# A change to a kernel

A Trainium2 kernel in raw Bass. Each change is traced through the code before it is run; then its result is given, and at the end why.

## The inputs

From the reference program:

~~~python
D_MODEL = 1024
BATCH = 1
SEQ = 256
DEPTH = 1
N_META = 16
BLOCK = 128
PAD_FRONT = BLOCK - N_META
HEAD_DIM = 64
FOX_HEADS = 8
SWA_Q_HEADS = 8
SWA_KV_HEADS = 2
WINDOW = 128
N_BUCKETS = 32
MAX_DISTANCE = 128
D_FF = 2816
EPS = 1e-6
NEG = -1e30
FORGET_BIAS_INIT = 2.0
FOX_W = FOX_HEADS * HEAD_DIM
SWA_QW = SWA_Q_HEADS * HEAD_DIM
SWA_KVW = SWA_KV_HEADS * HEAD_DIM
D_IN = 3 * FOX_W + FOX_HEADS + SWA_QW + 2 * SWA_KVW + 2 * D_MODEL
CHUNK = 64
CONV_CH = D_MODEL // 2
CONV_WIDTH = 31
RET_HEADS = 8
RET_DV = (D_MODEL // 2) // RET_HEADS
RET_DK = RET_DV // 2
D_MIX = CONV_CH + RET_HEADS * RET_DV
N_MEM = 256
XATTN_HEADS = 4
XATTN_HEAD_DIM = D_MODEL // XATTN_HEADS
D_FF_2 = 4 * D_MODEL
ROPE_BASE = 10000.0
IN_SPLITS = (CONV_CH, CONV_CH, RET_HEADS * RET_DK, RET_HEADS * RET_DK, RET_HEADS * RET_DV, RET_HEADS * RET_DV)
D_IN_2 = sum(IN_SPLITS)
_drawn_inputs = setup_inputs
def setup_inputs(seed=0):
    out = dict(first_inputs(seed))
    for name, value in second_inputs(seed + 1).items():
        if name != "x":
            out[name + "_2"] = value
    return out
def setup_inputs(seed=0):
    import zlib
    import numpy as np
    out = dict(_drawn_inputs(seed))
    spreads = {}
    factors = {'forget_bias': 2.85,
     'swa_q_norm': 4.727,
     'swa_k_norm': 5.326,
     'swa_sinks': 8.0,
     'norm_mix_w_2': 3.348,
     'conv_b_2': 3.731,
     'conv_ln_w_2': 6.958,
     'conv_ln_b_2': 7.993,
     'ret_gn_w_2': 8.0,
     'norm_xattn_w_2': 8.0,
     'norm_mem_w_2': 8.0,
     'norm_mlp_w_2': 12.037}
    for name, (base, spread) in spreads.items():
        noise = np.random.default_rng([zlib.crc32(name.encode()), seed]).standard_normal(out[name].shape)
        drawn = base * np.exp(spread * noise) if base else spread * noise
        out[name] = __import__('jax').numpy.asarray(drawn.astype(out[name].dtype))
    for name, factor in factors.items():
        out[name] = (out[name] * factor).astype(out[name].dtype)
    return out
~~~

## The kernel

This version passes the check below. Parts that the changes do not touch are left out, as marked.

~~~python
from contextlib import ExitStack
import numpy as np
import concourse.bass as bass
from concourse import mybir
F32 = mybir.dt.float32
F32R = mybir.dt.float32r
I32 = mybir.dt.int32
ALU = mybir.AluOpType
ACT = mybir.ActivationFunctionType
AX = mybir.AxisListType
P = 128
D = 1024
KT = D // P
HALF = KT // 2
NX = 256
# ... lines 16 to 23 left out
HEADS = 8
HD = 64
# ... lines 26 to 28 left out
BUCKETS = 32
CONV = 512
TAPS = 31
# ... lines 32 to 46 left out
V_FOXQ, V_FOXK, V_SWAQ, V_SWAK, V_FBIAS, V_FREQ, V_CONVB, V_LNW, V_LNB, V_GNW, V_SINK = (
# ... lines 48 to 52 left out
SEL_TOP = 2 * BATCH - 2 + HD
SEL_BIAS, SEL_LOW, SEL_SCALE, SEL_ROW = (SEL_TOP + P + n for n in range(4))
SEL_COLS = SEL_ROW + 2 * BATCH
REL_X = 384
REL_M = 272
REL_COPIES = 32
# ... lines 59 to 68 left out
def build(nc, io):
# ... lines 70 to 74 left out
        at = c if like is None else like
        assert at not in plain
        return c + 1 - (len(plain) if at > plain[0] else 0)
    ctx = ExitStack()
    with ctx:
        def sem(name):
            return ctx.enter_context(nc.semaphore(name))
        top = [((nc.sbuf_base + 63) // 64) * 64]
        def place(name, shape, dt=F32, at=None):
            size = int(np.prod(shape[1:])) * 4
            size = (size + 31) // 32 * 32
            where = top[0] if at is None else at[0]
            t = nc.alloc_sbuf_tensor_at(name, shape, dt, offset=where)
            if at is None:
                top[0] += size
            else:
                at[0] += size
                assert at[0] <= nc.sbuf_usable_end, (name, at[0])
            return t
# ... lines 94 to 96 left out
        x2 = place("x2", [P, KT, 2, W2], F32R)
        res = place("res", [P, KT, W2])
        ones = place("ones", [P, P])
# ... lines 100 to 105 stand in the diff
        convw = place("convw", [P, 4 * TAPS])
        epsc = place("epsc", [P, 2])
        rstd = place("rstd", [P, W2])
# ... lines 109 to 120 left out
        at = [area]
        hid2 = place("hid2", [P, 2 * F2T * NX], F32R, at)
        at = [area]
        sq8 = place("sq8", [P, KT, W2], F32, at)
        at = [area]
# ... lines 126 to 130 left out
        vm = place("vm", [HD + META, 640], F32, at)
# ... lines 132 to 143 left out
        at = [work_at]
# ... lines 145 to 147 left out
        at = [hd_at]
        qk_root = place("qk_root", [P, SEG], F32, at)
        qk_inv = place("qk_inv", [P, SEG], F32, at)
        at = [gate_at]
# ... lines 152 to 159 left out
        onehot = place("onehot", [BUCKETS + 1, REL_X + REL_M], F32, at)
# ... lines 161 to 163 left out
        at = [area]
# ... lines 165 to 172 left out
        v2_at = at[0]
        v2 = place("v2", [P, 2, 512], F32, at)
        rg = place("rg", [P, 4, NX], F32, at)
# ... lines 176 to 182 stand in the diff
        col_root = place("col_root", [P, 3, 4], F32, at)
        col_inv = place("col_inv", [P, 3, 4], F32, at)
        msq = place("msq", [P, 2, NX], F32, at)
        decay_at = at[0]
        decay = place("decay", [P, HEADS, 384], F32, at)
        at = [glu_at]
        qx = place("qx", [P, KT, NX], F32, at)
        at = [v2_at]
        vmem = place("vmem", [P, 2, D], F32, at)
        at = [decay_at]
# ... lines 193 to 195 left out
        at = [area + 2 * F2T * NX * 4]
# ... lines 197 to 201 left out
        ps = [ctx.enter_context(nc.psum_tensor(f"bank{i}", [P, 512], F32)) for i in range(8)]
# ... lines 203 to 205 left out
        rel_wide = nc.dram_tensor("rel_copies", (REL_COPIES, HEADS, REL_X + REL_M), F32, kind="Internal")
# ... lines 207 to 222 left out
        const_in, pos_in = sem("const_in"), sem("pos_in")
# ... lines 224 to 242 left out
        cb_sig, glu_done, conv_step = sem("cb_sig"), sem("glu_done"), sem("conv_step")
        rot_mm, rot_step, rg_done = sem("rot_mm"), sem("rot_step"), sem("rg_done")
        m_scaled, m_hi, m_lo, m_sq, m_stat, m_sd, m_inv, m_bc, m_r = (
# ... lines 246 to 253 stand in the diff
        c_hi, c_lo = sem("c_hi"), sem("c_lo")
        xv_tr, xv_copied = sem("xv_tr"), sem("xv_copied")
        xs_s, xs_max, xs_neg, xs_exp, xs_inv, xs_norm, xs_tr, xs_pt, xs_pv, xo_hi, xo_lo = (
# ... lines 257 to 286 left out
        def split_hi(act, c0, per, i, j):
# ... lines 288 to 296 left out
            nc.scalar.activation(whi[:, s, 0:tiles * P], raw[:, s, 0:tiles * P], ACT.Copy).then_inc(w_hi, 1)
# ... lines 298 to 329 left out
        def token_sums(out, src, toks, cols, start, stop):
            n = cols.shape[-1]
            for b, tok in enumerate(toks):
                mm = nc.tensor.matmul(out[:, b * n:(b + 1) * n], src[:, tok:tok + P], cols, start=start and b == 0,
                                      stop=stop and b == len(toks) - 1)
            return mm
# ... lines 336 to 339 left out
        def blocks(width):
            return (0, P, SEG) if width == T else (0, P)
        one_col = ones[:, 0:1]
        head_cols = same[:, :].rearrange("p (h d) -> p h d", h=2)[:, :, 0]
# ... lines 344 to 347 left out
        def pe_stat(pe, n, full):
# ... lines 349 to 351 left out
            token_sums(STAT, sqsum, blocks(T if full else NX), one_col, True, True).then_inc(stat_mm, 1)
        def pe_norm(pe, n, full):
# ... lines 354 to 356 left out
            spread(STAT[:, P:], inv, blocks(T if full else NX)).then_inc(norm_bc, 1)
# ... lines 358 to 368 left out
        def act_x(n, m, full):
            nc.scalar.activation(x_tile(0, m, full), res_tile(m, full), ACT.Copy, scale=gain(n, m)).then_inc(x_hi, 1)
        def act_square(n, m, full, par):
            dst = sqsum if isinstance(m, int) and m == 0 else sq[:, par, :]
            nc.scalar.activation(flat_or_two(dst, full), res_tile(m, full), ACT.Square).then_inc(sq_ready, 1)
        def dve_square(dve, n, m, full, par):
# ... lines 375 to 380 left out
            nc.vector.tensor_tensor(sqsum[:, 0:width], sqsum[:, 0:width], sq[:, par, 0:width], ALU.add).then_inc(sq_added, 1)
# ... lines 382 to 385 left out
        def act_norm(act, n, full):
# ... lines 387 to 389 left out
            nc.scalar.activation(root[:, 0:nb], STAT[:, 0:nb], ACT.Sqrt, bias=epsc[:, 0:1],
                                 scale=1.0 / D).then_inc(norm_sd, 1)
# ... lines 392 to 533 left out
        def act_residual(act, name, n, full, cpm, prep=True):
# ... lines 535 to 537 left out
            def body(i, edge):
                for j in range(per):
                    split_hi(act, c0, per, i, j + LEAD)
                    if j % cpm == cpm - 1:
# ... lines 542 to 544 left out
                        if n == N_FINAL:
                            k = mpb * i + m
                            nc.scalar.activation(two(og[:, k, :]), res_tile(k, False), ACT.Copy,
                                                 scale=gain(n, k)).then_inc(og_set, 1)
            bodies(act, counts[name], per, body)
        def dve_residual(dve, name, n, full, cpm, scale, prep=True):
# ... lines 551 to 701 left out
        def pe_scores(pe, p):
# ... lines 703 to 710 left out
            for tok, lo, n in ((0, 0, SEG), (P, SEG, T)):
                for half in range(2):
                    b = HD * half
                    mm = nc.tensor.matmul(ps[4 + half][:, lo:lo + n], qn[b:b + HD, p, tok:tok + P],
                                          kn[b:b + HD, kt, 0:n], start=True, stop=True)
            mm.then_inc(at_s, 1)
        turn_banks = (ps[6], ps[3])
        def pe_turn(pe, p):
# ... lines 719 to 723 left out
            for half, bank in enumerate(turn_banks):
                for n, lo in enumerate((0, SEG, 2 * SEG)):
                    nc.tensor.transpose(bank[:, n * P:(n + 1) * P], att[:, half, lo:lo + P], ident[:, :])
                nc.tensor.transpose(bank[:, 3 * P:4 * P], attm[:, half, :], ident[:, :]).then_inc(at_tr, 1)
        def pe_values(pe, p):
# ... lines 729 to 734 left out
            halves = [(b, slice(col + b, col + b + HD)) for b in (0, HD)]
            for half, (b, own) in enumerate(halves):
                nc.tensor.matmul(ps[7][b:b + HD, 0:NX], v0[:, own], pts[:, half, 0:NX], start=True, stop=False)
            for half, (b, own) in enumerate(halves):
                nc.tensor.matmul(ps[7][b:b + HD, P:NX], v1[:, own], pts[:, half, NX:NX + P], start=False, stop=False)
            for b, own in halves:
                mm = nc.tensor.matmul(ps[7][b:b + HD, 0:NX], vm[b:b + META, own], pts[b:b + META, :, 3 * P:4 * P],
# ... lines 742 to 766 left out
        def act_turned(act, p):
            for half, bank in enumerate(turn_banks):
                act.wait_ge(at_tr, 2 * p + half + 1)
                if p:
                    act.wait_ge(at_pv, p)
                nc.scalar.activation(pts[:, half, :], bank[:, :], ACT.Copy).then_inc(at_pt, 1)
# ... lines 773 to 779 stand in the diff
                nc.scalar.activation(qk_pair[:, :], sel[:, 0:1].to_broadcast([P, W2]), ACT.Copy,
                                     scale=0.0).then_inc(qk_const, 1)
            if q == 1:
                act.wait_ge(acc_free, mg + 1)
                nc.scalar.activation(fabs[:, :], fa[:, :], ACT.Abs,
                                     bias=vecs[0:HEADS, V_FBIAS:V_FBIAS + 1]).then_inc(f_act, 1)
                act.wait_ge(f_act, 1)
                nc.scalar.activation(fexp[:, :], fabs[:, :], ACT.Exp, scale=-1.0).then_inc(f_act, 1)
                act.wait_ge(f_act, 2)
                nc.scalar.activation(flog[:, :], fexp[:, :], ACT.Ln, bias=ones[0:HEADS, 0:1]).then_inc(f_act, 1)
            if 3 <= q < 3 + QKT:
                t = q - 3
                dst, width, _ = qk_tile(t)
# ... lines 793 to 795 left out
                nc.scalar.activation(sq[:, t % 2, 0:width], dst, ACT.Square).then_inc(qk_sq, 1)
            if q in SQRT_AT:
                b = SQRT_AT.index(q)
                n = batch_width(b)
                bias = (epsc[:, 0:1], epsc[:, 1:2], sel[:, SEL_BIAS:SEL_BIAS + 1])[b]
                scale = (1.0 / HD, 1.0, sel[:, SEL_SCALE:SEL_SCALE + 1])[b]
# ... lines 802 to 804 left out
                nc.scalar.activation(qk_root[:, 0:n], ps[7][:, 0:n], ACT.Sqrt, bias=bias, scale=scale).then_inc(qk_sd, 1)
            if q - 1 in SQRT_AT:
# ... lines 807 to 811 left out
                nc.scalar.activation(qk_hi[:, 0:n], qk_inv[:, 0:n], ACT.Copy).then_inc(qk_hi_set, 1)
            if q == 7:
                act.wait_ge(rel_mm, 1)
                nc.scalar.activation(relrow[:, 0:REL_X], ps[4][0:HEADS, 0:REL_X], ACT.Copy).then_inc(rel_row, 1)
                nc.scalar.activation(relrow[:, REL_X:], ps[5][0:HEADS, 0:REL_M], ACT.Copy).then_inc(rel_row, 1)
            if V_FIRST + 2 <= q <= GATES + 1:
# ... lines 818 to 820 left out
                nc.scalar.activation(v0[:, col], v_bank(t)[:, 0:P], ACT.Copy).then_inc(v_copied, 1)
                for b, at_col in ((0, P), (HD, 3 * P)):
                    nc.scalar.activation(vm[b:b + META, t * P + b:t * P + b + HD],
                                         v_bank(t)[b:b + META, at_col + b:at_col + b + HD], ACT.Copy).then_inc(v_copied, 1)
                nc.scalar.activation(v1[:, col], v_bank(t)[:, 2 * P:3 * P], ACT.Copy).then_inc(v_copied, 1)
        def act_softmax(act, u):
# ... lines 827 to 832 left out
            nc.scalar.activation(a[:, 0:SEG], a[:, 0:SEG], ACT.Exp, bias=neg[:, 0:1],
                                 accum_out=total[:, 0:1]).then_inc(at_exp, 1)
            if u >= 8:
                h = head(u)
                nc.scalar.activation(small[:, 12 + 2 * half:14 + 2 * half], neg, ACT.Exp,
                                     bias=vecs[:, V_SINK + h:V_SINK + h + 1]).then_inc(at_exp, 1)
            nc.scalar.activation(a[:, SEG:SEG + T], a[:, SEG:SEG + T], ACT.Exp, bias=neg[:, 1:2],
# ... lines 840 to 842 left out
        def act_heads_out(act, t):
            act.wait_ge(at_pv, t + 1)
            nc.scalar.activation(oy2[:, t, 0, :], ps[7][:, 0:NX], ACT.Copy).then_inc(o_hi, 1)
# ... lines 846 to 879 left out
        def dve_qk_norm(dve, q):
            if q in SQRT_AT:
# ... lines 882 to 886 left out
                nc.vector.reciprocal(qk_inv[:, 0:n], qk_root[:, 0:n]).then_inc(qk_inv_set, 1)
            if q - 1 in SQRT_AT:
# ... lines 889 to 895 left out
                for half, at_col, own in ((0, 0, slice(0, n)), (1, SEG, slice(n - P, n))):
                    rows = slice(half * HD, (half + 1) * HD)
                    nc.vector.scalar_tensor_tensor(qk_pair[rows, at_col:at_col + own.stop - own.start], qk_hi[rows, own],
                                                   sel[rows, SEL_LOW:SEL_LOW + 1], qk_inv[rows, own], ALU.mult,
                                                   ALU.add).then_inc(qk_r, 1)
            for t in NORMED.get(q, ()):
                dst, width, col = qk_tile(t)
# ... lines 903 to 908 left out
        def dve_mix_read(dve, q):
# ... lines 910 to 913 left out
            elif q <= QKT:
                dst, width, _ = qk_tile(q - 1)
# ... lines 916 to 948 left out
        def dve_scores(dve, u):
# ... lines 950 to 952 left out
            if u < 8:
# ... lines 954 to 958 left out
                nc.vector.scalar_tensor_tensor(bm[:, 0:SEG], ckb[:, h, 0:SEG], cq[:, h:h + 1], mask[:, 0:SEG],
                                               ALU.add, ALU.add).then_inc(at_bias, 1)
                nc.vector.scalar_tensor_tensor(bm[:, SEG:], ckb[:, h, :], cq[:, HEADS + h:HEADS + h + 1],
                                               mask[:, SEG:], ALU.add, ALU.add).then_inc(at_bias, 1)
# ... lines 963 to 977 left out
        def dve_probs(dve, p):
            total, inverse = small[:, 8:12], small[:, 16:20]
            dve.wait_ge(at_exp, exps(2 * p + 1))
            if p >= 4:
                nc.vector.tensor_tensor(total, total, small[:, 12:16], ALU.add).then_inc(at_sum, 1)
                dve.wait_ge(at_sum, p - 3)
            nc.vector.reciprocal(inverse, total).then_inc(at_inv, 1)
# ... lines 985 to 1004 left out
        def act_branch(act):
            for m in range(KT):
# ... lines 1007 to 1012 left out
                nc.scalar.activation(oy2[:, 8 + m, 0, :], hd[:, 0:NX], ACT.Copy).then_inc(y_hi, 1)
        def dve_branch(dve):
# ... lines 1015 to 1017 left out
            for m in range(KT):
# ... lines 1019 to 1022 left out
                for br, dst in enumerate((tg, tu)):
                    nc.vector.tensor_tensor(dst[:, 0:NX], ps[banks[bg + 2 * m + br]][:, 0:NX], gate[:, 2 * m + br, :],
# ... lines 1025 to 1028 left out
                nc.vector.tensor_tensor(hd[:, 0:NX], tg[:, 0:NX], tu[:, 0:NX], ALU.add).then_inc(y_step, 1)
# ... lines 1030 to 1046 left out
        def pe_mixb(pe):
            for q in range(STEPS):
# ... lines 1049 to 1068 left out
                if MEM0 < q <= MEM0 + KT:
                    e = q - MEM0 - 1
                    pe.wait_ge(m_sq, e + 1)
                    token_sums(ps[5], msq[:, e % 2, :], blocks(NX), one_col, e == 0, e == KT - 1).then_inc(m_stat, 1)
                if q == 15:
                    pe.wait_ge(m_inv, 1)
                    pe.wait_ge(rot_step, 12)
                    spread(ps[7], col_inv[:, 0, :], blocks(NX)).then_inc(m_bc, 1)
                if 9 <= q < 13:
# ... lines 1078 to 1081 left out
                    nc.tensor.matmul(ps[6 + e % 2][:, 0:NX], swap[:, :], qr[:, e, :], start=True, stop=True).then_inc(rot_mm, 1)
                if RV < q <= RV + 4:
                    t = q - 1 - RV
                    pe.wait_ge(acc_free, sgrp + q)
                    if t:
# ... lines 1087 to 1094 stand in the diff
                if q == LN0 + 1:
                    pe.wait_ge(conv_step, 4 * TAPS)
                    pe.wait_ge(ra_dec, HEADS)
                    for t in range(4):
                        mm = nc.tensor.matmul(ps[4][:, 0:NX], ones[:, :], cy[:, t, :], start=t == 0, stop=t == 3)
                    mm.then_inc(ln_mu, 1)
                if q == LN0 + 2:
                    for t in range(4):
                        pe.wait_ge(ln_sq, t + 1)
                        mm = token_sums(ps[5], csq[:, t, :], blocks(NX), one_col, t == 0, t == 3)
                    mm.then_inc(ln_var, 1)
                if q == LN0 + 3:
                    pe.wait_ge(ln_r, 1)
                    spread(ps[5][:, P:], col_inv[:, 2, :], blocks(NX)).then_inc(ln_bc, 1)
        def pe_retention(pe, r):
# ... lines 1110 to 1124 left out
            if r % 2 == 0 and 0 <= r // 2 - 1 < HEADS // 2:
                u = r // 2 - 1
                pe.wait_ge(ra_dec, 2 * u + 2)
                pe.wait_ge(rv_copied, u + 1)
                if u == 0:
                    pe.wait_ge(rot_step, 8)
                else:
                    pe.wait_ge(ry_copied, u)
                for part, (queries, lo) in enumerate(((slice(0, NX), 0), (slice(P, NX), NX))):
                    for half in range(2):
                        b, h = HD * half, 2 * u + half
                        n = queries.stop - queries.start
# ... lines 1137 to 1168 stand in the diff
                if q == 0:
                    act_norm(act, N_MIXB, False)
                if q == 1:
                    act.wait_ge(angle_step, ANGLE_STEPS)
                    nc.scalar.activation(sinv[:, :], angle[:, :], ACT.Sin).then_inc(cs_act, 1)
                    nc.scalar.activation(cosv[:, :], angle[:, :], ACT.Sin, scale=0.5).then_inc(cs_act, 1)
                if MEM0 <= q < MEM0 + KT:
# ... lines 1176 to 1180 left out
                    nc.scalar.activation(msq[:, e % 2, :], mem[:, e, :], ACT.Square).then_inc(m_sq, 1)
                    act.wait_ge(m_sq, e + 1)
                    nc.scalar.activation(mem[:, e, :], mem[:, e, :], ACT.Copy, scale=gain(N_MEM, e)).then_inc(m_scaled, 1)
# ... lines 1184 to 1186 left out
                if q == MEM0 + KT + 1:
                    act.wait_ge(m_stat, KT)
                    nc.scalar.activation(col_root[:, 0, 0:2], ps[5][:, 0:2], ACT.Sqrt, bias=epsc[:, 0:1],
                                         scale=1.0 / D).then_inc(m_sd, 1)
                if q == 15:
                    act.wait_ge(m_bc, 1)
                    nc.scalar.activation(memr[:, :], ps[7][:, 0:NX], ACT.Copy).then_inc(m_r, 1)
                if RV + 2 <= q < RV + 6:
                    t = q - 2 - RV
                    act.wait_ge(rv_tr, t + 1)
                    nc.scalar.activation(v2[:, :, t * P:(t + 1) * P], two(ps[3][:, NX:512]), ACT.Copy).then_inc(rv_copied, 1)
                if 17 <= q < 21:
                    act.wait_ge(acc_free, sgrp + q)
                    src = tg if q % 2 else tu
                    nc.scalar.activation(rg[:, q - 17, :], src[:, 0:NX], ACT.Silu).then_inc(rg_done, 1)
                if q >= RET0:
                    act_retention(act, q - RET0)
                if q == LN0 + 2:
                    for t in range(4):
                        act.wait_ge(ln_cen, t + 1)
                        nc.scalar.activation(csq[:, t, :], cy[:, t, :], ACT.Square).then_inc(ln_sq, 1)
                if q == LN0 + 3:
                    act.wait_ge(ln_var, 1)
                    nc.scalar.activation(col_root[:, 2, 0:2], ps[5][:, 0:2], ACT.Sqrt, bias=epsc[:, 0:1],
                                         scale=1.0 / CONV).then_inc(ln_sd, 1)
            act_conv_out(act)
        def act_conv_out(act):
            for t in range(4):
                act.wait_ge(ln_n, t + 1)
                nc.scalar.activation(cy[:, t, :], cy[:, t, :], ACT.Silu,
                                     bias=vecs[:, V_LNB + t:V_LNB + t + 1]).then_inc(ln_z, 1)
            for t in range(4):
# ... lines 1219 to 1247 stand in the diff
                src = glu[:, t, j:j + NX]
                w = convw[:, t * TAPS + j:t * TAPS + j + 1]
                if j == 0:
                    dve.wait_ge(glu_done, t + 1)
                    nc.vector.tensor_scalar(cy[:, t, :], src, w, vecs[:, V_CONVB + t:V_CONVB + t + 1], ALU.mult,
                                            ALU.add).then_inc(conv_step, 1)
                else:
                    dve.wait_ge(conv_step, n - 1)
                    nc.vector.scalar_tensor_tensor(cy[:, t, :], src, w, cy[:, t, :], ALU.mult, ALU.add).then_inc(conv_step, 1)
        def dve_mixb(dve):
            for q in range(STEPS):
# ... lines 1259 to 1261 left out
                if q == 3:
# ... lines 1263 to 1265 left out
                    nc.vector.tensor_scalar(cosv[:, :], cosv[:, :], -2.0, 1.0, ALU.mult, ALU.add).then_inc(cs_dve, 1)
                dve_mixb_read(dve, q)
                if 10 <= q < 14:
# ... lines 1269 to 1276 left out
                    nc.vector.tensor_tensor(qr[:, e, :], qr[:, e, :], hd[:, 0:NX], ALU.add).then_inc(rot_step, 1)
                if q == 14:
                    dve.wait_ge(m_sd, 1)
                    nc.vector.reciprocal(col_inv[:, 0, 0:2], col_root[:, 0, 0:2]).then_inc(m_inv, 1)
                if q == LN0 + 3:
                    dve.wait_ge(ln_sd, 1)
                    nc.vector.reciprocal(col_inv[:, 2, 0:2], col_root[:, 2, 0:2]).then_inc(ln_r, 1)
# ... lines 1284 to 1289 left out
                if q == LN0 + 1:
                    dve.wait_ge(ln_mu, 1)
                    for t in range(4):
                        nc.vector.scalar_tensor_tensor(cy[:, t, :], ps[4][:, 0:NX], -1.0 / CONV, cy[:, t, :], ALU.mult,
                                                       ALU.add).then_inc(ln_cen, 1)
            dve.wait_ge(ln_bc, 1)
            for t in range(4):
                nc.vector.scalar_tensor_tensor(cy[:, t, :], cy[:, t, :], vecs[:, V_LNW + t:V_LNW + t + 1],
# ... lines 1298 to 1301 left out
        def dve_mixb_read(dve, q):
# ... lines 1303 to 1306 left out
            elif q < 20:
                dst = tu if q % 2 else tg
# ... lines 1309 to 1316 left out
                nc.vector.tensor_tensor(dst[:, 0:NX], out, rstd[:, 0:NX], ALU.mult).then_inc(acc_free, 1)
# ... lines 1318 to 1322 left out
            else:
                if q == 20:
                    dve.wait_ge(m_r, 1)
                nc.vector.tensor_tensor(km[:, q - 20, :], out, memr[:, :], ALU.mult).then_inc(acc_free, 1)
        def dve_retention(dve, r):
            if r % 2 == 1 and r // 2 < HEADS // 2:
# ... lines 1329 to 1331 left out
                else:
                    dve.wait_ge(ry_mm, u)
                dve.wait_ge(ra_mm, u + 1)
# ... lines 1335 to 1361 stand in the diff
                nc.vector.tensor_tensor(oz2[:, t, 1, :], zt[:, t % 2, :], oz2[:, t, 0, :], ALU.subtract).then_inc(z_lo, 1)
        qc, qg = first["xq"]
        XSTEPS = counts["xq"] + counts["memv"]
        def pe_xattn(pe):
            rhs = x_rhs("packed")
            for m in range(XSTEPS + 2):
# ... lines 1368 to 1381 left out
                if KT < m <= XSTEPS:
# ... lines 1383 to 1386 left out
                    src = tu if e % 2 else tg
                    for tt in range(2):
                        mm = nc.tensor.transpose(ps[3][:, tt * P:(tt + 1) * P], src[:, tt * P:(tt + 1) * P], ident[:, :])
# ... lines 1390 to 1408 left out
        def pe_xturn(pe, h):
# ... lines 1410 to 1413 left out
            for t in range(2):
                for qt in range(2):
                    mm = nc.tensor.transpose(ps[6][:, t * NX + qt * P:t * NX + (qt + 1) * P],
                                             p[:, qt * NX + t * P:qt * NX + (t + 1) * P], ident[:, :])
# ... lines 1418 to 1429 left out
        def act_xattn(act):
            for m in range(XSTEPS + 3):
# ... lines 1432 to 1435 left out
                if m < KT:
                    nc.scalar.activation(mem2[:, m, 0, :], mem[:, m, :], ACT.Copy).then_inc(m_hi, 1)
                if m % 2 == 1 and 0 <= (m - 3) // 2 < XHEADS:
                    act_xexp(act, (m - 3) // 2)
                if KT + 2 <= m < XSTEPS + 2:
                    e = m - 2 - KT
                    act.wait_ge(xv_tr, e + 1)
                    nc.scalar.activation(vmem[:, :, e * P:(e + 1) * P], two(ps[3][:, 0:NX]), ACT.Copy).then_inc(xv_copied, 1)
# ... lines 1444 to 1454 left out
        def act_xcopy(act, h):
# ... lines 1456 to 1458 left out
            nc.scalar.activation(xpt[:, h % 2, :], ps[6][:, :], ACT.Copy).then_inc(xs_pt, 1)
        def act_xout(act, h):
            act.wait_ge(xs_pv, h + 1)
            nc.scalar.activation(oz2[:, 2 * h:2 * h + 2, 0, :], two(ps[7][:, :]), ACT.Copy).then_inc(xo_hi, 1)
        def dve_xattn(dve):
            for m in range(XSTEPS + 3):
# ... lines 1465 to 1467 left out
                if m < XSTEPS:
# ... lines 1469 to 1472 left out
                    else:
# ... lines 1474 to 1476 left out
                        dst = tu if e % 2 else tg
                        nc.vector.tensor_tensor(dst[:, 0:NX], out, memr[:, :], ALU.mult).then_inc(acc_free, 1)
# ... lines 1479 to 1495 left out
        def dve_xprobs(dve, h):
            s = xsmall[:, h, :]
            dve.wait_ge(xs_exp, 2 * h + 2)
            nc.vector.reciprocal(s[:, 6:8], s[:, 4:6]).then_inc(xs_inv, 1)
# ... lines 1500 to 1522 left out
        def act_up(act):
            def body(i, edge):
                for j in range(4):
# ... lines 1526 to 1529 left out
                    nc.scalar.activation(hid(0, 4 * i + j, NX), hd[:, 0:NX], ACT.Copy).then_inc(up_hhi, 1)
# ... lines 1531 to 1557 left out
        block = ctx.enter_context(nc.Block())
        @block.sync
# ... lines 1560 to 1595 left out
        @block.gpsimd
        def _(pool):
            nc.gpsimd.memset(ones[:, :], 1.0).then_inc(ones_set, 1)
            nc.gpsimd.memset(epsc[:, 0:1], EPS).then_inc(ones_set, 1)
            nc.gpsimd.memset(epsc[:, 1:2], HD * EPS).then_inc(ones_set, 1)
            for arrived in res_in:
# ... lines 1602 to 1608 stand in the diff
            def done(ins):
                step[0] += 1
                ins.then_inc(angle_step, 1)
# ... lines 1612 to 1615 left out
            done(nc.gpsimd.tensor_scalar(angle[:, :], posf[:, :], vecs[:, V_FREQ:V_FREQ + 1], None, ALU.mult))
            magic = 1.5 * 2.0 ** 23
            for period, bits in ((512 * np.pi, 10), (2 * np.pi, 15)):
                done(nc.gpsimd.tensor_scalar(turns[:, :], angle[:, :], float(1.0 / period), magic, ALU.mult, ALU.add))
                done(nc.gpsimd.tensor_scalar(turns[:, :], turns[:, :], -magic, None, ALU.add))
                rest = float(period)
                for p in range(3):
                    scale = 2.0 ** (np.floor(np.log2(abs(rest))) + 1 - bits)
                    piece = float(np.floor(rest / scale) * scale) if p < 2 else rest
# ... lines 1625 to 1633 left out
            pool.dma_start(onehot[:, :], io["onehot"]).then_inc(rel_const, 16)
# ... lines 1635 to 1659 left out
            for quarter in range(P // REL_COPIES):
                pool.wait_ge(pe_done, mc + REL_CHUNKS[quarter])
                rows = rel[quarter * REL_COPIES:(quarter + 1) * REL_COPIES, :, :]
                for col, n, start in ((0, P, 127), (SEG, P, 255), (P, META, REL_X + 127), (SEG + P, META, REL_X + 255)):
                    src = bass.AP(rel_wide, start - quarter * REL_COPIES, [
                        [HEADS * rel_row_size - 1, REL_COPIES], [rel_row_size, HEADS], [1, n]])
                    pool.dma_start(rows[:, :, col:col + n], src).then_inc(rel_in, 16)
# ... lines 1667 to 1669 left out
            pool.dma_start(decay[:, :, :], io["decay"]).then_inc(decay_in, 16)
        @block.scalar
        def _(act):
# ... lines 1673 to 1675 left out
            def first_hi(part):
                c, a, b = W_PARTS[part]
                act.wait_ge(part_in[part], 16)
                nc.scalar.activation(whi[:, c, a * P:b * P], raw[:, c, a * P:b * P],
                                     ACT.Copy).then_inc(part_hi[part][0], 1)
            def first_squares(a):
                nc.scalar.activation(sq8[:, a:a + HALF, 0:T], res[:, a:a + HALF, 0:T], ACT.Square).then_inc(sq_ready, 1)
# ... lines 1683 to 1709 left out
        @block.vector
        def _(dve):
# ... lines 1712 to 1728 left out
            nc.vector.tensor_tensor(sq8[:, 0:4, 0:T], sq8[:, 0:4, 0:T], sq8[:, 4:8, 0:T], ALU.add).then_inc(sq_added, 1)
            dve.wait_ge(sq_added, 1)
            nc.vector.tensor_tensor(sq8[:, 0:2, 0:T], sq8[:, 0:2, 0:T], sq8[:, 2:4, 0:T], ALU.add).then_inc(sq_added, 1)
            dve.wait_ge(sq_added, 2)
            nc.vector.tensor_tensor(sqsum[:, 0:T], sq8[:, 0, 0:T], sq8[:, 1, 0:T], ALU.add).then_inc(sq_added, 1)
            dve_ff_in(dve, "f1in", N_F1, T)
            dve_residual(dve, "f1out", N_MIX, True, 2, 0.5)
            dve_mix(dve)
            dve_branch(dve)
            dve_residual(dve, "wo", N_F2, False, 1, 1.0)
# ... lines 1739 to 1745 stand in the diff
            dve_residual(dve, "xo", N_MLP, False, 1, 1.0)
            dve_up(dve)
            dve_residual(dve, "down", N_FINAL, False, 4, 1.0, prep=False)
# ... lines 1749 to 1755 left out
        @block.tensor
        def _(pe):
            pe.wait_ge(ones_set, 3)
            for _ in range(WARM):
# ... lines 1760 to 1766 stand in the diff
                        lambda k: pe.wait_ge(y_lo, k + 1), late=1)
            pe_ff_in(pe, "f2in", N_F2, NX)
            pe_residual(pe, "f2out", 2, NX, ffn_rhs[NX], lambda k: pe.wait_ge(ffs["f2"]["hlo"], k + 1))
# ... lines 1770 to 1779 left out
def shape_constants():
    eye = np.eye(P, dtype=np.float32)
    block = np.kron(np.eye(2), np.ones((HD, HD))).astype(np.float32)
    sel, row = np.zeros((P, SEL_COLS), np.float32), np.arange(P)
    for h in range(2):
        for copy in range(2):
            sel[h * HD:(h + 1) * HD, SEL_TOP + copy * HD // 2 + h] = 1.0
    sel[:, SEL_SCALE] = np.where(row % (HD // 2) < 2, 1.0 / HD, 1.0)
    sel[:, SEL_BIAS] = np.where(row % (HD // 2) < 2, EPS, HD * EPS)
    sel[:, SEL_LOW] = np.where(row % HD < HD // 2, 0.0, -1.0)
    sel[:, SEL_ROW:] = row[:, None] % (HD // 2) == np.arange(2 * BATCH)
    half = RDK // 2
    swap = np.zeros((P, P), np.float32)
    for h in range(P // RDK):
        for i in range(half):
            swap[h * RDK + half + i, h * RDK + i] = -1.0
            swap[h * RDK + i, h * RDK + half + i] = 1.0
    freq = np.float32(10000.0) ** (-np.arange(half, dtype=np.float32) / np.float32(half))
    freq = np.tile(freq, P // half).astype(np.float32).reshape(P, 1)
# ... lines 1799 to 1802 left out
    onehot = np.zeros((BUCKETS + 1, REL_X + REL_M), np.float32)
    for v in range(REL_X):
        d = 255 - v
        onehot[bucket(d) if 0 <= d < WINDOW else BUCKETS, v] = 1.0
    for v in range(REL_M):
        onehot[bucket(271 - v), REL_X + v] = 1.0
    log_g = np.log1p(-np.exp2(-5.0 - np.arange(HEADS)))
    j, i = np.arange(P)[:, None], np.arange(NX)[None, :]
# ... lines 1811 to 1817 stand in the diff
    a = w.reshape(k // P // tiles, tiles, P, m // P, P).transpose(3, 0, 2, 1, 4)
    return a.reshape(-1, P, tiles * P)
def kernel(**inputs):
# ... lines 1821 to 1825 left out
        return np.stack([strips(x), strips(y)], axis=1).reshape(-1, P, KT * P)
# ... lines 1827 to 1838 left out
    order = np.concatenate([np.arange(HD) + HD * h for t in range(4) for h in (t, t + 4)])
# ... lines 1840 to 1843 left out
    ca, cb, rq, rk, rv, rg = np.split(w, np.cumsum([512, 512, 256, 256, 512]), axis=1)
    arrays["w_mixb"] = np.concatenate([turns(cb, ca)] + [strips(x) for x in (rq, rk, rv, rg)])
# ... lines 1846 to 1857 left out
    fbias = np.zeros((P, 1), np.float32)
    fbias[:HEADS, 0] = a["forget_bias"][0]
    arrays["vecs"] = np.concatenate(twice + [fbias, const["freq"]] + [
        columns(a[k]) for k in ("conv_b_2", "conv_ln_w_2", "conv_ln_b_2", "ret_gn_w_2")
    ] + [np.broadcast_to(a["swa_sinks"][0], (P, HEADS))], axis=1)
# ... lines 1863 to 1869 stand in the diff
    io = {k[3:]: nc.dram_tensor(k, v.shape, mybir.dt.from_np(v.dtype), kind="ExternalInput").ap()
          for k, v in arrays.items()}
    io["out"] = nc.dram_tensor("out", (P, KT, NX), F32, kind="ExternalOutput").ap()
# ... lines 1873 to 1875 left out
~~~

## The check

Each version is built for the chip and then run in the instruction-level simulator with its race detector on. The run must end, and the outputs must be finite and agree with the reference within bounds. A version can fail by a data race, a semaphore race, a deadlock, NaN or inf, wrong values, a read of memory that it has not written, or a refusal by the build. The simulator fills memory that was never written with NaN and refuses most reads of bytes that still belong to an earlier tile. The race detector takes semaphore waits and drains, with what follows from them, as order. Queue order serves between TensorE's matmuls and transposes, except in the row-tile case below; on another engine it does not order a compute instruction's write after an earlier compute instruction's read, whatever the distance. It also counts as data races, when nothing orders them, two engines on one PSUM bank and 32-partition quadrant, reads included; two matmuls from different row tiles of one tiling mode into one bank and quadrant; and two Pool instructions in which different Q7 cores both read or both write the same 16 partitions, the cores being counted from each operand's start partition. A wait on an engine's compute instruction covers its earlier compute instructions. Most reads of SBUF or PSUM bytes last written under another tensor's name are refused, padding included.

## Change 1, to the kernel above

~~~diff
--- before.py
+++ after.py
@@ -100,6 +100,7 @@
         same = place("same_head", [P, P])
         ident = place("ident", [P, P])
         swap = place("swap", [P, P])
+        center = place("center", [P, P])
         sel = place("sel", [P, SEL_COLS])
         gains = place("gains", [P, 8 * KT])
         vecs = place("vecs", [P, V_COLS])
@@ -176,7 +177,6 @@
         cosv = place("cosv", [P, NX], F32, at)
         sinv = place("sinv", [P, NX], F32, at)
         amat = place("amat", [P, 2, 384], F32, at)
-        yr = place("yr", [P, 2, NX], F32, at)
         zt = place("zt", [P, 2, NX], F32, at)
         csq = place("csq", [P, 4, NX], F32, at)
         memr = place("memr", [P, NX], F32, at)
@@ -246,8 +246,8 @@
             sem(s) for s in ("m_scaled", "m_hi", "m_lo", "m_sq", "m_stat", "m_sd", "m_inv", "m_bc", "m_r"))
         rv_tr, rv_copied = sem("rv_tr"), sem("rv_copied")
         ra_mm, ra_dec, ry_mm, ry_copied = (sem(s) for s in ("ra_mm", "ra_dec", "ry_mm", "ry_copied"))
-        gn_mu, gn_cen, gn_sq, gn_var, gn_sd, gn_r, gn_bc, gn_n, gn_z = (
-            sem(s) for s in ("gn_mu", "gn_cen", "gn_sq", "gn_var", "gn_sd", "gn_r", "gn_bc", "gn_n", "gn_z"))
+        gn_sq, gn_var, gn_sd, gn_r, gn_bc, gn_n, gn_z = (
+            sem(s) for s in ("gn_sq", "gn_var", "gn_sd", "gn_r", "gn_bc", "gn_n", "gn_z"))
         ln_mu, ln_cen, ln_sq, ln_var, ln_sd, ln_r, ln_bc, ln_n, ln_z = (
             sem(s) for s in ("ln_mu", "ln_cen", "ln_sq", "ln_var", "ln_sd", "ln_r", "ln_bc", "ln_n", "ln_z"))
         z_hi, z_lo = sem("z_hi"), sem("z_lo")
@@ -773,7 +773,7 @@
         def act_mix_extra(act, q):
             if q == 0:
                 act_norm(act, N_MIX, True)
-                act.wait_ge(const_in, 64)
+                act.wait_ge(const_in, 80)
                 nc.scalar.activation(qk_row[:, :, :].rearrange("p n (h d) -> p (n h) d", h=2),
                                      sel[:, SEL_ROW:SEL_ROW + 2 * BATCH].unsqueeze(2).to_broadcast([P, 2 * BATCH, HD]),
                                      ACT.Copy).then_inc(qk_const, 1)
@@ -1087,8 +1087,8 @@
                         pe.wait_ge(rv_copied, t)
                     src = tu if t % 2 else tg
                     for tt in range(2):
-                        mm = nc.tensor.transpose(ps[3][:, NX + tt * P:NX + (tt + 1) * P], src[:, tt * P:(tt + 1) * P],
-                                                 ident[:, :])
+                        mm = nc.tensor.matmul(ps[3][:, NX + tt * P:NX + (tt + 1) * P], src[:, tt * P:(tt + 1) * P],
+                                              center[:, :], start=True, stop=True)
                     mm.then_inc(rv_tr, 1)
                 if q >= RET0:
                     pe_retention(pe, q - RET0)
@@ -1137,32 +1137,27 @@
                         mm = nc.tensor.matmul(ps[6][b:b + HD, queries], v2[:, part, h * HD:(h + 1) * HD],
                                               amat[:, half, lo:lo + n], start=part == 0, stop=part == 1)
                 mm.then_inc(ry_mm, 1)
-            if r >= 6 and r % 2 == 0 and (r - 6) // 2 < 4:
-                t = (r - 6) // 2
+            if r >= 3 and r % 2 == 1 and (r - 3) // 2 < 4:
+                t = (r - 3) // 2
+                pe.wait_ge(gn_sq, t + 1)
+                if t:
+                    pe.wait_ge(gn_sd, t)
+                else:
+                    pe.wait_ge(m_r, 1)
+                if t >= 2:
+                    pe.wait_ge(gn_n, t - 1)
+                token_sums(ps[7], msq[:, t % 2, :], blocks(NX), head_cols, True, True).then_inc(gn_var, 1)
+            if r >= 5 and r % 2 == 1 and (r - 5) // 2 < 4:
+                t = (r - 5) // 2
                 pe.wait_ge(gn_r, t + 1)
-                pe.wait_ge(gn_cen, min(t + 2, 4))
+                if t:
+                    pe.wait_ge(gn_n, t)
                 for b, tok in enumerate(blocks(NX)):
                     for h in range(2):
                         v = col_inv[:, 1, 2 * b + h:2 * b + h + 1].to_broadcast([P, HD])
                         mm = nc.tensor.matmul(ps[7][h * HD:(h + 1) * HD, NX + tok:NX + tok + P], v, ident[:, :],
                                               start=True, stop=True)
                 mm.then_inc(gn_bc, 1)
-            if r >= 3 and r % 2 == 1 and (r - 3) // 2 < 4:
-                t = (r - 3) // 2
-                pe.wait_ge(ry_copied, t + 1)
-                if t == 0:
-                    pe.wait_ge(m_r, 1)
-                if t >= 2:
-                    pe.wait_ge(gn_n, t - 1)
-                nc.tensor.matmul(ps[7][:, 0:NX], same[:, :], yr[:, t % 2, :], start=True, stop=True).then_inc(gn_mu, 1)
-            if r >= 4 and r % 2 == 0 and (r - 4) // 2 < 4:
-                t = (r - 4) // 2
-                pe.wait_ge(gn_sq, t + 1)
-                if t == 0:
-                    pe.wait_ge(rv_copied, 4)
-                if t:
-                    pe.wait_ge(gn_sd, t)
-                token_sums(ps[3], msq[:, t % 2, :], blocks(NX), head_cols, True, True).then_inc(gn_var, 1)
         def act_mixb(act):
             for q in range(STEPS):
                 split_hi(act, sc, 1, q, LEAD)
@@ -1219,29 +1214,24 @@
                 act.wait_ge(ln_z, t + 1)
                 nc.scalar.activation(oz2[:, 4 + t, 0, :], cy[:, t, :], ACT.Copy).then_inc(c_hi, 1)
         def act_retention(act, r):
+            if r >= 4 and r % 2 == 0 and (r - 4) // 2 < 4:
+                t = (r - 4) // 2
+                act.wait_ge(gn_var, t + 1)
+                if t:
+                    act.wait_ge(gn_r, t)
+                nc.scalar.activation(col_root[:, 1, :], ps[7][:, 0:4], ACT.Sqrt, bias=epsc[:, 0:1],
+                                     scale=1.0 / HD).then_inc(gn_sd, 1)
             if r >= 2 and r % 2 == 0 and (r - 2) // 2 < 4:
                 t = (r - 2) // 2
                 act.wait_ge(ry_mm, t + 1)
                 if t >= 2:
-                    act.wait_ge(gn_z, t - 1)
-                nc.scalar.activation(yr[:, t % 2, :], ps[6][:, 0:NX], ACT.Copy).then_inc(ry_copied, 1)
-            if r >= 5 and r % 2 == 1 and (r - 5) // 2 < 4:
-                t = (r - 5) // 2
-                act.wait_ge(gn_var, t + 1)
-                if t:
-                    act.wait_ge(gn_r, t)
-                nc.scalar.activation(col_root[:, 1, :], ps[3][:, 0:4], ACT.Sqrt, bias=epsc[:, 0:1],
-                                     scale=1.0 / HD).then_inc(gn_sd, 1)
+                    act.wait_ge(gn_var, t - 1)
+                nc.scalar.activation(msq[:, t % 2, :], ps[6][:, 0:NX], ACT.Square).then_inc(gn_sq, 1)
+                nc.scalar.activation(csq[:, t, :], ps[6][:, 0:NX], ACT.Copy).then_inc(ry_copied, 1)
             if r >= 7 and r % 2 == 1 and (r - 7) // 2 < 4:
                 t = (r - 7) // 2
                 act.wait_ge(gn_z, t + 1)
                 nc.scalar.activation(oz2[:, t, 0, :], zt[:, t % 2, :], ACT.Copy).then_inc(z_hi, 1)
-            if r >= 3 and r % 2 == 1 and (r - 3) // 2 < 4:
-                t = (r - 3) // 2
-                act.wait_ge(gn_cen, t + 1)
-                if t >= 2:
-                    act.wait_ge(gn_var, t - 1)
-                nc.scalar.activation(msq[:, t % 2, :], yr[:, t % 2, :], ACT.Square).then_inc(gn_sq, 1)
         def conv_taps(dve, a, b):
             for n in range(a, min(b, 4 * TAPS)):
                 t, j = n // (2 * TAPS) * 2 + n % 2, n % (2 * TAPS) // 2
@@ -1335,27 +1325,23 @@
                 for half in range(2):
                     nc.vector.tensor_tensor(amat[:, half, :], ps[4 + half][:, 0:384], decay[:, 2 * u + half, :],
                                             ALU.mult).then_inc(ra_dec, 1)
-            if r >= 3 and r % 2 == 1 and (r - 3) // 2 < 4:
-                t = (r - 3) // 2
-                dve.wait_ge(gn_mu, t + 1)
-                nc.vector.scalar_tensor_tensor(yr[:, t % 2, :], ps[7][:, 0:NX], -1.0 / HD, yr[:, t % 2, :], ALU.mult,
-                                               ALU.add).then_inc(gn_cen, 1)
-            if r >= 5 and r % 2 == 1 and (r - 5) // 2 < 4:
-                t = (r - 5) // 2
-                dve.wait_ge(gn_sd, t + 1)
-                if t:
-                    dve.wait_ge(gn_bc, t)
-                nc.vector.reciprocal(col_inv[:, 1, :], col_root[:, 1, :]).then_inc(gn_r, 1)
             if r >= 6 and r % 2 == 0 and (r - 6) // 2 < 4:
                 t = (r - 6) // 2
+                dve.wait_ge(ry_copied, t + 1)
                 dve.wait_ge(gn_bc, t + 1)
-                nc.vector.scalar_tensor_tensor(yr[:, t % 2, :], yr[:, t % 2, :], vecs[:, V_GNW + t:V_GNW + t + 1],
+                nc.vector.scalar_tensor_tensor(csq[:, t, :], csq[:, t, :], vecs[:, V_GNW + t:V_GNW + t + 1],
                                                ps[7][:, NX:512], ALU.mult, ALU.mult).then_inc(gn_n, 1)
                 dve.wait_ge(gn_n, t + 1)
                 dve.wait_ge(rg_done, t + 1)
                 if t >= 2:
                     dve.wait_ge(z_lo, t - 1)
-                nc.vector.tensor_tensor(zt[:, t % 2, :], yr[:, t % 2, :], rg[:, t, :], ALU.mult).then_inc(gn_z, 1)
+                nc.vector.tensor_tensor(zt[:, t % 2, :], csq[:, t, :], rg[:, t, :], ALU.mult).then_inc(gn_z, 1)
+            if r >= 4 and r % 2 == 0 and (r - 4) // 2 < 4:
+                t = (r - 4) // 2
+                dve.wait_ge(gn_sd, t + 1)
+                if t:
+                    dve.wait_ge(gn_bc, t)
+                nc.vector.reciprocal(col_inv[:, 1, :], col_root[:, 1, :]).then_inc(gn_r, 1)
             if r >= 7 and r % 2 == 1 and (r - 7) // 2 < 4:
                 t = (r - 7) // 2
                 dve.wait_ge(z_hi, t + 1)
@@ -1602,7 +1588,7 @@
                 pool.wait_ge(arrived, 16)
             pool.dma_start(ident[:, :], io["ident"]).then_inc(ident_in, 16)
             pool.dma_start(vecs[:, :], io["vecs"]).then_inc(vec_in, 16)
-            for dst, name in ((same, "same"), (swap, "swap"), (convw, "convw"), (sel, "sel")):
+            for dst, name in ((same, "same"), (swap, "swap"), (center, "center"), (convw, "convw"), (sel, "sel")):
                 pool.dma_start(dst[:, :], io[name]).then_inc(const_in, 16)
             pool.dma_start(posi[:, :], io["positions"]).then_inc(pos_in, 16)
             step = [0]
@@ -1739,7 +1725,7 @@
             dve_ff_in(dve, "f2in", N_F2, NX)
             dve_residual(dve, "f2out", N_MIXB, False, 2, 0.5)
             dve.wait_ge(glu_zero, 1)
-            dve.wait_ge(const_in, 64)
+            dve.wait_ge(const_in, 80)
             dve_mixb(dve)
             dve_residual(dve, "wo2", N_XATT, False, 1, 1.0)
             dve_xattn(dve)
@@ -1760,7 +1746,7 @@
                 filler()
             pe_ff_in(pe, "f1in", N_F1, T)
             pe_residual(pe, "f1out", 2, T, ffn_rhs[T], lambda k: pe.wait_ge(ffs["f1"]["hlo"], k + 1))
-            pe.wait_ge(const_in, 64)
+            pe.wait_ge(const_in, 80)
             pe_mix(pe)
             pe_branch(pe)
             pe_residual(pe, "wo", 1, NX, pair_rhs(oy2, 8),
@@ -1811,7 +1797,7 @@
     seen = j // HD <= i // HD
     full = np.exp(log_g[:, None, None] * np.abs(i - j)) * seen * RDK ** -0.5
     decay = np.concatenate([full, full[:, :, 0:P]], axis=2).transpose(1, 0, 2)
-    return {"ident": eye, "same": block, "swap": swap, "freq": freq, "sel": sel,
+    return {"ident": eye, "same": block, "swap": swap, "center": eye - block / np.float32(HD), "freq": freq, "sel": sel,
             "onehot": onehot, "decay": np.ascontiguousarray(decay.astype(np.float32))}
 def strips(w, tiles=KT):
     k, m = w.shape
@@ -1863,7 +1849,7 @@
     arrays["convw"] = a["conv_w_2"].T.reshape(4, P, TAPS).transpose(1, 0, 2).reshape(P, 4 * TAPS)
     arrays["positions"] = np.broadcast_to(a["positions_2"].reshape(1, NX), (P, NX))
     arrays["rel_table"] = a["rel_bias_table"]
-    for k in ("ident", "same", "swap", "sel", "onehot", "decay"):
+    for k in ("ident", "same", "swap", "center", "sel", "onehot", "decay"):
         arrays[k] = const[k]
     nc = bacc.Bacc("TRN2", target_bir_lowering=False, num_devices=1)
     arrays = {f"in_{k}": np.ascontiguousarray(v) for k, v in arrays.items()}
~~~

### Trace

1. Hunks in order.
 - A `center` tile [P, P] is placed beside `swap`: 512 bytes per partition.
 - `yr` (2 x 256 floats, 2048 bytes) goes from its region, so `zt`, `csq`, `memr` and later tiles there move down.
 - Semaphores `gn_mu` and `gn_cen` go.
 - `act_mix_extra` waits `const_in` 80.
 - The `rv` transposes into `ps[3][:, NX:]` become matmuls with `center`.
 - `pe_retention`: the `gn_mu` matmul goes, `gn_var` moves from `ps[3]` to `ps[7]`, and the `gn_bc` block changes its r parity and its waits.
 - `act_retention`: the root reads `ps[7][:, 0:4]`; Square and Copy read `ps[6]` into `msq` and `csq`.
 - `dve_retention`: centring goes, `gn_n` and `gn_z` work on `csq`, and the reciprocal moves to even r.
 - Pool loads five constants; the DVE and PE waits become 80; the host adds `center`.

2. Constants. Pool's loop now issues same, swap, center, convw, sel, each `.then_inc(const_in, 16)`, so the total is 80. All three printed waits ask for 80, the full sum, so no subset of the DMAs can satisfy them. `center` is written by its DMA under its own name, and PE passes `const_in` 80 before `pe_mix`, long before the `rv` matmul. Closed.

3. Arithmetic of centring. The matmul takes `src` as lhsT (K = channels, M = 128 tokens) and `center` as the moving operand (K = channels, N = 128). Output[token, ch] is the sum over c of src[c, token] times (I - block/64)[c, ch], so each 64-channel head loses its mean. Retention is linear in v over tokens, so `ps[6]` already holds centred y. The old code subtracted the mean after retention, which is the same value. Both operands are F32 in SBUF, the output is 128 columns of one bank, and each matmul has start=True with no accumulation to lose. Values agree.

4. `msq` and `ps[6]`. Square(t) writes `msq[:, t % 2]` at r = 2 + 2t after `ry_mm` t+1. For t = 2 it waits `gn_var` >= 1, so var(0) has read slot 0; t = 3 waits for var(1) likewise. The earlier memory squares in `msq` were consumed by the eight `m_stat` sums, and the memory root waited for `m_stat` KT. Copy to `csq` comes after Square on the same engine and increments `ry_copied`, and PE waits `ry_copied` u before overwriting `ps[6]`. A wait on the Copy covers the Square. Closed.

5. `csq`. Copy(t) writes slot t; DVE waits `ry_copied` t+1 before gn_n(t), then `gn_n` t+1 before reading it for `gn_z`. Could the LN squares overwrite slot t while DVE still uses it? They sit at `q == LN0 + 2` on ACT, and ACT's z_hi(3) at r = 13 waits `gn_z` 4. The values of LN0 and RET0 are in left-out lines, so this order is not settled by the printed code. The verdict does not rest on it.

6. Deadlock. PE runs var(0) at r = 3; var(1), bc(0) at r = 5; var(2), bc(1) at r = 7; var(3), bc(2) at r = 9; bc(3) at r = 11.
 - ACT runs root(0) at r = 4, root(1) at r = 6, root(2) at r = 8, root(3) at r = 10.
 - DVE runs recip(0) at r = 4, then gn_n(0) and recip(1) at r = 6, gn_n(1) and recip(2) at r = 8.
 - var(1) needs `gn_sd` 1, and bc(0) needs `gn_r` 1 from recip(0). gn_n(0) needs `gn_bc` 1, root(1) needs `gn_var` 2 and `gn_r` 1, and recip(1) needs `gn_sd` 2 and `gn_bc` 1.
 - var(2) needs `gn_sq` 3, `gn_sd` 2 and `gn_n` 1. Each wait is met by work earlier in this listing, so no cycle shows.

7. `ps[7]`, PE writes against DVE reads. gn_n(t) reads `ps[7][:, NX:512]` after bc(t). The next PE write is var(t+2), which waits `gn_n` >= t+1. For t = 0, var(2) waits `gn_n` 1, so gn_n(0) is finished. bc(1) waits `gn_n` 1 as well. Before var(0), `m_r` covers the `memr` copy out of `ps[7]`. Closed.

8. `ps[7]`, PE writes against ACT's root. Does anything order bc(0) with root(1)? Both statistics and broadcast now sit in one bank: the sums in columns 0:4 across all 128 partitions, the broadcast in columns 256:512 across partitions 0:64 and 64:128.
 - PE at r = 5 issues var(1), which raises `gn_var` to 2, then bc(0). The only wait between them is `pe.wait_ge(gn_r, t + 1)` with t = 0, that is `gn_r` >= 1; the `gn_n` wait is skipped.
 - ACT at r = 6 does `act.wait_ge(gn_var, 2)` and `act.wait_ge(gn_r, 1)`, then reads `ps[7][:, 0:4]` for root(1).
 - recip(0) raises `gn_r` to 1 after root(0) only. It needs nothing from root(1).
 So bc(0) and root(1) are released by the same conditions, and neither waits on the other.

9. Testing for an indirect order. `gn_bc` is waited on only by DVE. recip(1) waits `gn_bc` 1, but root(1) does not wait for recip(1). PE meets `gn_sd` 2 only in var(2) at r = 7, after bc(0). ACT's first `gn_z` wait is z_hi(0) at r = 7, after root(1); Square(2) follows root(1) in r = 6. In `act_mixb`, `split_hi` runs first at each q, and its waits are in left-out lines, so an incidental order through a weight slot cannot be excluded from print. It would have to wait for a chunk consumed by PE after bc(0).

10. The old code kept `gn_var` in `ps[3]`, away from the broadcast, and guarded `ps[7]` with `pe.wait_ge(gn_cen, min(t + 2, 4))` before bc(t): the reader of the next tile's statistic in that bank had finished. That wait went with `gn_cen`, and no wait on `gn_sd` t+2 stands in its place. The gap repeats for bc(1) with root(2) and bc(2) with root(3): `gn_r` 2 and `gn_r` 3 again come from the previous tile.

11. Disjoint columns do not help. The Trainium skill's PSUM page says that a TensorE write and a ScalarE read in one bank and 32-partition quadrant collide even at disjoint columns. Root(1) reads every quadrant, and bc(0) writes every quadrant.

12. Remaining places. `ps[3]` no longer carries statistics, so dropping `rv_copied` 4 there is harmless. `col_inv[:, 1]` is rewritten by recip(t) only after `gn_bc` t, and `col_root[:, 1]` by root(t) only after `gn_r` t.

13. Weighing: arithmetic, constants and progress close. The first fault is bc(0) against root(1) in `ps[7]`, a bank conflict on explicit waits, with only an unseen weight wait able to mask it. The `csq` reuse by the LN squares is a lesser open point. The forecast is a data race on a PSUM bank.

Verdict before the run: it fails with a data race (chance of passing: 8 in 100).

### Result

The version failed with a data race.

~~~text
PsumBankConflict: PSUM bank conflict (core 0): Activation READ(bank7) and the earlier PE WRITE(bank7) both use PSUM bank 7, partitions 0-31, and nothing orders them: the earlier instruction is PE instruction #4906 and engine Activation is only synchronized with PE instructions through #4903.
Prior Instruction I-8555 :  PE Matmult out=[dt.float32@bank7_set+384:[[512, 64], [1, 128]]] in=[dt.float32@ident_56_set:[[128, 128], [1, 128]], dt.float32@col_inv_124_set+6:[[12, 128], [0, 64]]] start_tensor_calc=True stop_tensor_calc=True tile_size=(128, 64) tile_position=(0, 0) 
Current Instruction I-1916 : ACT Activation wait:S[gn_r]>=1 out=[dt.float32@col_root_123_set+4:[[12, 128], [1, 4]]] in=[dt.float32@bank7_set:[[512, 128], [1, 4]], dt.float32@epsc_63_set:[[2, 128], [1, 1]], 0.015625, 0] func=ActivationFunctionType.Sqrt  update:S[gn_sd]++1
~~~

## Trying a fix

Step 8 found it: I-8555, PE #4906, is `gn_bc` tile 0 at bank7+384; I-1916 is root(1), waiting `gn_r`>=1, with PE covered through #4903. Repair: separate banks. Broadcasts use `ps[3]` after `rv_copied` 4, avoiding a later-step wait. Step 5's `csq` reuse gets a wait.

~~~diff
--- before.py
+++ after.py
@@ -1153,8 +1153,10 @@
                 if t:
                     pe.wait_ge(gn_n, t)
+                else:
+                    pe.wait_ge(rv_copied, 4)
                 for b, tok in enumerate(blocks(NX)):
                     for h in range(2):
                         v = col_inv[:, 1, 2 * b + h:2 * b + h + 1].to_broadcast([P, HD])
-                        mm = nc.tensor.matmul(ps[7][h * HD:(h + 1) * HD, NX + tok:NX + tok + P], v, ident[:, :],
+                        mm = nc.tensor.matmul(ps[3][h * HD:(h + 1) * HD, NX + tok:NX + tok + P], v, ident[:, :],
                                               start=True, stop=True)
                 mm.then_inc(gn_bc, 1)
@@ -1200,4 +1202,5 @@
                     for t in range(4):
                         act.wait_ge(ln_cen, t + 1)
+                        act.wait_ge(gn_z, t + 1)
                         nc.scalar.activation(csq[:, t, :], cy[:, t, :], ACT.Square).then_inc(ln_sq, 1)
                 if q == LN0 + 3:
@@ -1331,5 +1334,5 @@
                 dve.wait_ge(gn_bc, t + 1)
                 nc.vector.scalar_tensor_tensor(csq[:, t, :], csq[:, t, :], vecs[:, V_GNW + t:V_GNW + t + 1],
-                                               ps[7][:, NX:512], ALU.mult, ALU.mult).then_inc(gn_n, 1)
+                                               ps[3][:, NX:512], ALU.mult, ALU.mult).then_inc(gn_n, 1)
                 dve.wait_ge(gn_n, t + 1)
                 dve.wait_ge(rg_done, t + 1)
~~~

Root(t+1) and bc(t) now use different banks, while `gn_n` t still orders each broadcast after the previous DVE read. `rv_copied` 4 clears ACT's reads of `ps[3]`; the old kernel met that count by r = 4, so r = 5 should progress. The `gn_z` wait closes the possible `csq` overwrite, but could stall if LN0 lies too early. Hidden users of `ps[3]` are a smaller risk; a pass is likely. Chance of passing: 85 in 100.

The patched version passed the check.

The run confirms that separate banks remove the reported conflict; it was not run on a chip. The patch cures the fault but gives up sharing `ps[7]`, and bc(0) now also waits for all four `rv` copies. The `gn_z` wait rests on the unprinted values of LN0 and RET0, and the free use of `ps[3]` rests on other left-out lines; the one run tested them only together. The wait `gn_n` t-1 before var(t) is no longer needed for bank 7; no run tested leaving it out.

## Why change 1 failed

The check's rule decides: two engines on one PSUM bank and quadrant need order, reads included. Before the change, statistics and their root used `ps[3]`, so in the printed retention code only PE and DVE used bank 7, ordered by waits, and `m_r` ordered the earlier ACT copy to `memr`. A run on a chip could go wrong too: by the Trainium skill's PSUM page, hardware does not arbitrate, raises `PSUM_COLLISION`, and colliding reads mostly return wrong data (not run).

The trace in hindsight. Step 8 decided it. Step 9 left open that an unseen weight wait in `split_hi` might order the pair; the first run settles that none did. Step 5's doubt about `csq` is not settled: the patched version adds a wait there, and its pass does not show whether that wait was needed.

Step 7 is too general: after bc(2) the next PE write is bc(3), not a var(4), and it waits `gn_n` 3, so PE against DVE is still ordered. One conflict was missed: step 7 tests PE against DVE only. In the failing version, gn_n(0) on DVE reads `ps[7][:, NX:512]` after `gn_bc` 1, while root(1) on ACT reads the same bank, and no printed wait orders them. The patched version does not have it, because gn_n reads `ps[3]`.

To carry over. When a value is moved into a PSUM bank that other work uses, check for every tile that each engine's access to a bank and 32-partition quadrant, reads included, is ordered against the other engines' by waits or drains, or by what follows from them. Here that includes the next tile's root against this tile's broadcast and its reader.
